# Vector-engine issue order of the second-half low-part splits in the pipelined modulation and first-projection loop

A Trainium2 kernel in Tile, reviewed for correctness before it was run.

## The reference

~~~python
import jax, jax.numpy as jnp
from jax import lax
import numpy as np
D_MODEL = 1024
BATCH = 1
SEQ = 1024
DEPTH = 1
N_BRANCH = 4
MIX = D_MODEL // 4
ML_HEADS = 4
ML_DH = MIX // ML_HEADS
ML_CHUNK = 64
GLA_HEADS = 4
GLA_DH = MIX // GLA_HEADS
GLA_RANK = 16
GLA_TAU = 16.0
GLA_CHUNK = 16
CONF_WIDTH = 31
SC_WIDTH = 3
FFN_WIDTH = 3
FFN_HIDDEN = ((8 * D_MODEL // 3 + 255) // 256) * 256
EPS = 1e-6
IN_SPLITS = (
    ("ml_q", MIX), ("ml_k", MIX), ("ml_v", MIX), ("ml_o", MIX),
    ("ml_i", ML_HEADS), ("ml_f", ML_HEADS),
    ("gla_q", MIX), ("gla_k", MIX), ("gla_v", MIX), ("gla_r", MIX), ("gla_a", GLA_RANK),
    ("conf", 2 * MIX),
    ("sc", 3 * MIX),
    ("gate", N_BRANCH * D_MODEL),
)
IN_WIDTH = sum(w for _, w in IN_SPLITS)
kernel_name = "hybrid_gated_mlstm_gla_conformer_shortconv_block"
def rms_norm(x, g):
    xf = x.astype(jnp.float32)
    y = xf * lax.rsqrt(jnp.mean(xf * xf, axis=-1, keepdims=True) + EPS)
    return (y * g.astype(jnp.float32)).astype(x.dtype)
def layer_norm(x, g, b):
    xf = x.astype(jnp.float32)
    mu = jnp.mean(xf, axis=-1, keepdims=True)
    xc = xf - mu
    y = xc * lax.rsqrt(jnp.mean(xc * xc, axis=-1, keepdims=True) + EPS)
    return (y * g.astype(jnp.float32) + b.astype(jnp.float32)).astype(x.dtype)
def head_rms_norm(t, g, n_heads):
    Bn, S, H, d = t.shape
    tf = t.astype(jnp.float32)
    y = tf * lax.rsqrt(jnp.mean(tf * tf, axis=-1, keepdims=True) + EPS)
    y = y * g.astype(jnp.float32).reshape(n_heads, d)
    return y.reshape(Bn, S, H * d)
def causal_dwconv(x, w):
    K, C = w.shape
    return lax.conv_general_dilated(
        x, w[:, None, :].astype(x.dtype), window_strides=(1,), padding=[(K - 1, 0)],
        dimension_numbers=("NWC", "WIO", "NWC"), feature_group_count=C)
def split_columns(proj):
    out = {}
    off = 0
    for name, width in IN_SPLITS:
        out[name] = proj[..., off:off + width]
        off += width
    return out
def split_heads(t, n_heads):
    return t.reshape(t.shape[:2] + (n_heads, t.shape[-1] // n_heads))
def to_chunks(t, L):
    Bn, S, H = t.shape[:3]
    t = t.reshape((Bn, S // L, L, H) + t.shape[3:])
    return jnp.moveaxis(t, (1, 3), (0, 2))
def from_chunks(t):
    NC, Bn, H, L = t.shape[:4]
    t = jnp.moveaxis(t, (0, 2), (1, 3))
    return t.reshape((Bn, NC * L, H) + t.shape[4:])
def mlstm_chunked(q, k, v, i_pre, f_pre):
    f32 = jnp.float32
    Bn, S, H, Dk = q.shape
    Dv = v.shape[-1]
    L = ML_CHUNK
    xs = (to_chunks(q.astype(f32) * (Dk ** -0.5), L), to_chunks(k.astype(f32), L),
          to_chunks(v.astype(f32), L), to_chunks(i_pre.astype(f32), L),
          to_chunks(jax.nn.log_sigmoid(f_pre.astype(f32)), L))
    causal = jnp.tril(jnp.ones((L, L), dtype=bool))
    def step(carry, chunk):
        C, n, m = carry
        qc, kc, vc, ic, fc = chunk
        b = jnp.cumsum(fc, axis=-1)
        logD = jnp.where(causal, b[..., :, None] - b[..., None, :] + ic[..., None, :], -jnp.inf)
        g = b + m[..., None]
        mt = jnp.maximum(g, jnp.max(logD, axis=-1))
        w_inter = jnp.exp(g - mt)
        qk = jnp.einsum('bhtd,bhsd->bhts', qc, kc) * jnp.exp(logD - mt[..., None])
        num = (w_inter[..., None] * jnp.einsum('bhtd,bhde->bhte', qc, C)
               + jnp.einsum('bhts,bhse->bhte', qk, vc))
        den = w_inter * jnp.einsum('bhtd,bhd->bht', qc, n) + jnp.sum(qk, axis=-1)
        h = num / jnp.maximum(jnp.abs(den), jnp.exp(-mt))[..., None]
        bL = b[..., -1]
        a = bL[..., None] - b + ic
        m_new = jnp.maximum(bL + m, jnp.max(a, axis=-1))
        w = jnp.exp(a - m_new[..., None])
        decay = jnp.exp(bL + m - m_new)
        C = decay[..., None, None] * C + jnp.einsum('bhs,bhsd,bhse->bhde', w, kc, vc)
        n = decay[..., None] * n + jnp.einsum('bhs,bhsd->bhd', w, kc)
        return (C, n, m_new), h
    init = (jnp.zeros((Bn, H, Dk, Dv), f32), jnp.zeros((Bn, H, Dk), f32), jnp.zeros((Bn, H), f32))
    _, h = lax.scan(step, init, xs)
    return from_chunks(h)
def gla_chunked(q, k, v, log_a):
    f32 = jnp.float32
    Bn, S, H, Dk = q.shape
    Dv = v.shape[-1]
    L = GLA_CHUNK
    xs = (to_chunks(q.astype(f32) * (Dk ** -0.5), L), to_chunks(k.astype(f32), L),
          to_chunks(v.astype(f32), L), to_chunks(log_a.astype(f32), L))
    causal = jnp.tril(jnp.ones((L, L), dtype=bool))
    def step(state, chunk):
        qc, kc, vc, lac = chunk
        b = jnp.cumsum(lac, axis=2)
        bL = b[:, :, -1:, :]
        q_dec = qc * jnp.exp(b)
        attn = jnp.where(causal, jnp.einsum('bhtd,bhsd->bhts', q_dec, kc * jnp.exp(-b)), 0.0)
        o = jnp.einsum('bhtd,bhde->bhte', q_dec, state) + jnp.einsum('bhts,bhse->bhte', attn, vc)
        k_dec = kc * jnp.exp(bL - b)
        state = jnp.exp(bL[:, :, 0, :])[..., None] * state + jnp.einsum('bhsd,bhse->bhde', k_dec, vc)
        return state, o
    _, o = lax.scan(step, jnp.zeros((Bn, H, Dk, Dv), f32), xs)
    return from_chunks(o)
def token_mixer(h, w_in, ml_i_bias, ml_f_bias, ml_norm_g, w_ml_out, gla_w_a2, gla_a_bias,
                gla_norm_g, w_gla_out, conf_dw_w, conf_dw_b, conf_ln_g, conf_ln_b, w_conf_out,
                conf_out_b, sc_dw_w, w_sc_out, merge_gate_b, w_o):
    Bn, S, _ = h.shape
    p = split_columns(h @ w_in)
    ml = mlstm_chunked(split_heads(p["ml_q"], ML_HEADS), split_heads(p["ml_k"], ML_HEADS),
                       split_heads(p["ml_v"], ML_HEADS), p["ml_i"] + ml_i_bias, p["ml_f"] + ml_f_bias)
    ml = head_rms_norm(ml, ml_norm_g, ML_HEADS).astype(h.dtype)
    y_ml = (ml * jax.nn.sigmoid(p["ml_o"])) @ w_ml_out
    log_a = jax.nn.log_sigmoid((p["gla_a"] @ gla_w_a2 + gla_a_bias).astype(jnp.float32)) / GLA_TAU
    gl = gla_chunked(split_heads(p["gla_q"], GLA_HEADS), split_heads(p["gla_k"], GLA_HEADS),
                     split_heads(p["gla_v"], GLA_HEADS), split_heads(log_a, GLA_HEADS))
    gl = head_rms_norm(gl, gla_norm_g, GLA_HEADS).astype(h.dtype)
    y_gla = (gl * jax.nn.silu(p["gla_r"])) @ w_gla_out
    a, g = jnp.split(p["conf"], 2, axis=-1)
    u = causal_dwconv(a * jax.nn.sigmoid(g), conf_dw_w) + conf_dw_b
    u = jax.nn.silu(layer_norm(u, conf_ln_g, conf_ln_b))
    y_conf = u @ w_conf_out + conf_out_b
    bg, cg, xv = jnp.split(p["sc"], 3, axis=-1)
    y_sc = (bg * causal_dwconv(cg * xv, sc_dw_w)) @ w_sc_out
    gates = jax.nn.sigmoid(p["gate"] + merge_gate_b).reshape(Bn, S, N_BRANCH, D_MODEL)
    merged = (gates[:, :, 0] * y_ml + gates[:, :, 1] * y_gla
              + gates[:, :, 2] * y_conf + gates[:, :, 3] * y_sc)
    return merged @ w_o
def conv_ffn(h, w_up, dw_w, w_down):
    u = causal_dwconv(h @ w_up, dw_w)
    a, v = jnp.split(u, 2, axis=-1)
    return (jax.nn.silu(a) * v) @ w_down
def setup_inputs(seed: int = 0) -> dict:
    key = jax.random.key(seed)
    keys = list(jax.random.split(key, 40))
    def nrm(shape, scale):
        return jax.random.normal(keys.pop(), shape, jnp.float32) * scale
    L = DEPTH
    D = D_MODEL
    return {
        "x": nrm((BATCH, SEQ, D), 1.0),
        "c": nrm((BATCH, D), 1.0),
        "ada_w": nrm((L, D, 6 * D), 0.5 * D ** -0.5),
        "ada_b": nrm((L, 6 * D), 0.02),
        "tm_pre_g": 1.0 + nrm((L, D), 0.05),
        "tm_post_g": 1.0 + nrm((L, D), 0.05),
        "cm_pre_g": 1.0 + nrm((L, D), 0.05),
        "cm_post_g": 1.0 + nrm((L, D), 0.05),
        "w_in": nrm((L, D, IN_WIDTH), D ** -0.5),
        "ml_i_bias": nrm((L, ML_HEADS), 0.1),
        "ml_f_bias": 3.0 + nrm((L, ML_HEADS), 0.5),
        "ml_norm_g": 1.0 + nrm((L, MIX), 0.05),
        "w_ml_out": nrm((L, MIX, D), MIX ** -0.5),
        "gla_w_a2": nrm((L, GLA_RANK, MIX), GLA_RANK ** -0.5),
        "gla_a_bias": nrm((L, MIX), 0.1),
        "gla_norm_g": 1.0 + nrm((L, MIX), 0.05),
        "w_gla_out": nrm((L, MIX, D), MIX ** -0.5),
        "conf_dw_w": nrm((L, CONF_WIDTH, MIX), CONF_WIDTH ** -0.5),
        "conf_dw_b": nrm((L, MIX), 0.02),
        "conf_ln_g": 1.0 + nrm((L, MIX), 0.05),
        "conf_ln_b": nrm((L, MIX), 0.02),
        "w_conf_out": nrm((L, MIX, D), MIX ** -0.5),
        "conf_out_b": nrm((L, D), 0.02),
        "sc_dw_w": nrm((L, SC_WIDTH, MIX), SC_WIDTH ** -0.5),
        "w_sc_out": nrm((L, MIX, D), MIX ** -0.5),
        "merge_gate_b": nrm((L, N_BRANCH * D), 0.02),
        "w_o": nrm((L, D, D), D ** -0.5),
        "ffn_w_up": nrm((L, D, 2 * FFN_HIDDEN), D ** -0.5),
        "ffn_dw_w": nrm((L, FFN_WIDTH, 2 * FFN_HIDDEN), FFN_WIDTH ** -0.5),
        "ffn_w_down": nrm((L, FFN_HIDDEN, D), FFN_HIDDEN ** -0.5),
    }
def reference(x, c, ada_w, ada_b, tm_pre_g, tm_post_g, cm_pre_g, cm_post_g, w_in, ml_i_bias,
              ml_f_bias, ml_norm_g, w_ml_out, gla_w_a2, gla_a_bias, gla_norm_g, w_gla_out,
              conf_dw_w, conf_dw_b, conf_ln_g, conf_ln_b, w_conf_out, conf_out_b, sc_dw_w,
              w_sc_out, merge_gate_b, w_o, ffn_w_up, ffn_dw_w, ffn_w_down):
    c_act = jax.nn.silu(c)
    for l in range(DEPTH):
        mod = (c_act @ ada_w[l] + ada_b[l])[:, None, :]
        sh_t, sc_t, g_t, sh_c, sc_c, g_c = jnp.split(mod, 6, axis=-1)
        h = rms_norm(x, tm_pre_g[l]) * (1.0 + sc_t) + sh_t
        y = token_mixer(h, w_in[l], ml_i_bias[l], ml_f_bias[l], ml_norm_g[l], w_ml_out[l],
                        gla_w_a2[l], gla_a_bias[l], gla_norm_g[l], w_gla_out[l], conf_dw_w[l],
                        conf_dw_b[l], conf_ln_g[l], conf_ln_b[l], w_conf_out[l], conf_out_b[l],
                        sc_dw_w[l], w_sc_out[l], merge_gate_b[l], w_o[l])
        x = x + g_t * rms_norm(y, tm_post_g[l])
        h = rms_norm(x, cm_pre_g[l]) * (1.0 + sc_c) + sh_c
        y = conv_ffn(h, ffn_w_up[l], ffn_dw_w[l], ffn_w_down[l])
        x = x + g_c * rms_norm(y, cm_post_g[l])
    return x
_drawn_inputs = setup_inputs
def setup_inputs(seed=0):
    import zlib
    import numpy as np
    out = dict(_drawn_inputs(seed))
    spreads = {}
    factors = {'tm_post_g': 3.828,
     'cm_pre_g': 2.903,
     'cm_post_g': 3.894,
     'ml_i_bias': 64.0,
     'ml_norm_g': 8.0,
     'gla_a_bias': 8.0,
     'gla_norm_g': 8.0,
     'conf_dw_b': 8.0,
     'conf_ln_g': 8.0,
     'conf_ln_b': 40.845,
     'conf_out_b': 29.215,
     'merge_gate_b': 8.0}
    for name, (base, spread) in spreads.items():
        noise = np.random.default_rng([zlib.crc32(name.encode()), seed]).standard_normal(out[name].shape)
        drawn = base * np.exp(spread * noise) if base else spread * noise
        out[name] = __import__('jax').numpy.asarray(drawn.astype(out[name].dtype))
    for name, factor in factors.items():
        out[name] = (out[name] * factor).astype(out[name].dtype)
    return out
~~~

## The kernel before

This version passed the check below.

Parts that the change does not touch are left out, as marked.

~~~python
from contextlib import ExitStack
import numpy as np
import concourse.bass as bass
import concourse.tile as tile
from concourse import mybir
from concourse._compat import with_exitstack
F32 = mybir.dt.float32
F32R = mybir.dt.float32r
U32 = mybir.dt.uint32
AF = mybir.ActivationFunctionType
ALU = mybir.AluOpType
AX = mybir.AxisListType
P = 128
S = 1024
D = 1024
HS = 512
KT = D // P
NB = 4
MIX = 256
HEADS = 4
DH = 64
NCH = S // P
CONF_W = 31
EARLY = 16
EP = (3, 2, 2)
# ... lines 26 to 28 left out
FIN_POOL = ((0, 1, 2), (0, 2))
W3 = 4
NX = 4
W0 = 14
N_FIRST = 8
W_POOL = (3,)
ML_RATE = 1.3
C_RATE = 0.45
LE = 3
LN = (4, 5)
VL = 8
C_TURN = 9
C_RATE2 = 0.85
GLA_RATE = 2.0
IN_ORDER = {"P": "G", "G": "G", "E": "", "O": "", "F": "", "W": "T"}
POOL_LO = range(8)
FFN = 2816
NF = FFN // P
EPS = 1e-6
TAU = 16.0
OFF = dict(q=0, k=256, v=512, o=768, i=1024, f=1028, gq=1032, gk=1288, gv=1544, gr=1800, ga=2056,
           ca=2072, cg=2328, sb=2584, sc=2840, sx=3096, gate=3352)
PROJ = ["sc", "sx", "sb", "ca", "cg", "q", "k", "v", "o", "gq", "gk", "gv", "gr"]
TILE_OF = {"misc": 0}
for _n, _nm in enumerate(PROJ):
    TILE_OF[_nm] = 1 + 2 * _n
NPROJ = 1 + 2 * len(PROJ)
PCOL = {}
# ... lines 57 to 62 left out
NPAR = _c
def pack(inputs):
# ... lines 65 to 68 left out
    def halves(w):
        return ktiles(w).reshape(P, 2, 4 * P).transpose(1, 0, 2)
    x = np.ascontiguousarray(f["x"][0].T.reshape(KT, P, S).transpose(1, 0, 2))
    ada = g("ada_w")
    ada_t = np.ascontiguousarray(ada.T).reshape(48, P, D)
    ada_k = ada[:, 4 * P:8 * P].reshape(KT, P, 4, P).transpose(2, 1, 0, 3).reshape(4, P, D)
    ada_a = np.stack([ada_t[8:16], np.concatenate([ada_t[0:4], ada_k])])
    ccol = f["c"].reshape(KT, P).T
    ada_b = ada_t[16:].reshape(16, 2, P, D).transpose(0, 2, 1, 3)
    w_in = g("w_in")
# ... lines 79 to 94 left out
    wb = np.stack(wb)
    wo = np.stack([halves(g("w_o")[:, P * n:P * n + P]) for n in range(KT)])
    wu = np.stack([halves(g("ffn_w_up")[:, P * n:P * n + P]) for n in range(2 * NF)])
    wd = g("ffn_w_down").reshape(NF, P, 2, HS).transpose(0, 2, 1, 3)
# ... lines 99 to 125 left out
def trunk_layer(ctx: ExitStack, tc: tile.TileContext, I, out, dump=None, stop=None):
# ... lines 127 to 137 left out
    V, A, G, T = (InOrder(e, n) for e, n in ((nc.vector, "V"), (nc.scalar, "A"), (nc.gpsimd, "G"), (nc.tensor, "T")))
    sb = ctx.enter_context(tc.tile_pool(name="sb", bufs=1))
    dr = ctx.enter_context(tc.tile_pool(name="dr", bufs=1, space=bass.MemoryType.DRAM))
# ... lines 141 to 143 left out
    def new(tag, shape, dt=F32, bufs=1, pool=sb):
        uid[0] += 1
        return pool.tile(shape, dt, tag=tag, name=f"{tag}_{uid[0]}", bufs=bufs)
    c4 = lambda shape=(P, S): new("c4", list(shape), bufs=4)
    def pool(name):
        st = ctx.enter_context(ExitStack())
        return st, st.enter_context(tc.tile_pool(name=name, bufs=1))
    mgp, mgpool = pool("mgp")
    pb_ = ctx.enter_context(tc.tile_pool(name="pb", bufs=1, space=bass.MemoryType.PSUM))
# ... lines 153 to 155 left out
    HH = (slice(0, HS), slice(HS, S))
    xt = new("mg", [P, KT, S], pool=mgpool)
    cbc = new("mi", [P, D])
    cth = c4()
    nc.sync.dma_start(cbc, I["c"][0].partition_broadcast(P))
    ada = [new(t, [P, 4, D]) for t in ("T1", "T2", "T4")]
    ada_sc = [ada[k // 4][:, k % 4, :] for k in range(KT)]
    ada_sh = [ada[2][:, k, :] for k in range(4)]
    xload = lambda k: nc.sync.dma_start(xt[:, k, :], I["x"][:, k, :])
    scload = lambda k: nc.sync.dma_start(ada_sc[k], I["ada_a"][0, k])
    scload(0)
    ccol = new("ccol", [P, 2, KT], pool=mgpool)
    nc.scalar.dma_start(ccol[:, 0], I["ccol"])
    par = new("par", [P, NPAR])
    cst = new("cst", [P, 2, P])
    umask = new("umask", [P, P], U32)
    a2 = new("a2", [96, MIX])
    ident, neg = cst[:, 0, :], cst[:, 1, :]
    one = new("one", [P, 1])
    V.memset(one, 1.0)
    ones = one.broadcast_to([P, P])
    zer = new("zer", [P, 1])
    V.memset(zer, 0.0)
    def pc(nm, n=0, w=1):
        o = PCOL[nm][0] + n
        return par[:, o:o + w]
    bdm = new("bdm", [P, 2])
    V.memset(bdm, 0.0)
    V.memset(bdm[0:DH, 0:1], 0.125)
    V.memset(bdm[DH:P, 1:2], 0.125)
    last = [None]
    def rstd_cols(ssq, n, scale, eng=None, dst=None):
        e = eng or G
        w = new("rs", [P, 4, 32], bufs=2)
        v, s, r, t = (w[:, i, 0:n] for i in range(4))
        V.tensor_scalar(v, ssq, scale, EPS, ALU.mult, ALU.add)
        A.activation(s, v, AF.Sqrt)
        last[0] = V.reciprocal(r, s).ins
        e.tensor_tensor(t, r, r, ALU.mult)
        e.tensor_tensor(t, t, v, ALU.mult)
        e.tensor_scalar(t, t, -0.5, 1.5, ALU.mult, ALU.add)
        last[0] = e.tensor_tensor(r if dst is None else dst, r, t, ALU.mult).ins
        return r if dst is None else dst
    def col_sums(src, n):
        ps = mps()
        for j in range(n):
            pe_last[0] = T.matmul(ps[:, j:j + 1], src[:, j * P:(j + 1) * P], one, start=True, stop=True).ins
        return ps[:, 0:n]
    def rows_bc(r, n, ps):
        for a in range(n):
            pe_last[0] = T.matmul(ps[:, a * P:(a + 1) * P], r[:, a:a + 1].broadcast_to([P, P]), ident,
                                  start=True, stop=True).ins
    def rows_dma(cols, n, dst, pool):
        ps = mps()
        T.transpose(ps[0:n, 0:P], cols, ident)
        rt = new("rt", [8, P], pool=pool)
        V.tensor_copy(rt[0:n], ps[0:n, 0:P])
        d = new(f"drow{uid[0]}", [n * P], pool=dr)
        nc.sync.dma_start(d.rearrange("(a p) -> a p", p=P), rt[0:n])
        nc.sync.dma_start(dst, d.partition_broadcast(P))
    vl, hl, pe_last = [None], [None], [None]
    def split(src, hi, lo, eng=None, bias=None):
        if bias is None:
            hl[0] = A.copy(hi, src).ins
            vl[0] = (eng or V).tensor_tensor(lo, src, hi.bitcast(F32), ALU.subtract).ins
        else:
            A.activation(hi, src, AF.Identity, bias=bias)
            last[0] = V.scalar_tensor_tensor(lo, src, bias, hi.bitcast(F32), ALU.add, ALU.subtract).ins
    def wsplit(src, eng=None):
        hi = new("wh", [P, HS], F32R, bufs=4)
        lo = new("wl", [P, HS], F32R, bufs=4)
        split(src, hi, lo, eng)
        return hi, lo
    def wslab(ap, eng=None):
        raw = new("wr", [P, HS], bufs=3)
        nc.sync.dma_start(raw, ap)
        return wsplit(raw, eng)
    BT = dict([("11", "B11"), ("12", "T3"), ("22", "B22"), ("T1", "T1"), ("T2", "T2"), ("T3", "T3"),
               ("T4", "T4")])
    BM, lm = {}, [None]
    def new_bm(*names):
        for nm in names:
            if nm == "21":
                ts = [new("B21", [P, HS], F32R, bufs=8) for _ in range(8)]
                BM[nm] = [(ts[2 * kk], ts[2 * kk + 1]) for kk in range(4)]
            else:
                t = new(BT[nm], [P, 2, 4, HS], F32R)
                BM[nm] = [(t[:, 0, kk, :], t[:, 1, kk, :]) for kk in range(4)]
    def h_split(nm, kk, src, eng=None, bias=None):
        split(src, *BM[nm][kk], eng, bias)
    def prod(ps, w, nm, start):
        hi, lo = w
        for kk in range(4):
            bh, bl = BM[nm][kk]
            ws = slice(kk * P, (kk + 1) * P)
            T.matmul(ps, hi[:, ws], bh, start=(start and kk == 0), stop=False, skip_group_check=not start)
            T.matmul(ps, hi[:, ws], bl, start=False, stop=False, skip_group_check=not start)
            lm[0] = T.matmul(ps, lo[:, ws], bh, start=False, stop=(kk == 3), skip_group_check=not start).ins
    def combos(kk, b11, b12, b21, b22):
        tt = {}
        tm = [c4((P, 2, HS)), c4((P, 2, HS))]
        for nm, a_, b_ in (("T1", b12, b11), ("T2", b22, "T1"), ("T3", b22, b12), ("T4", "T2", b21)):
            tt[nm] = tm[len(tt) // 2][:, len(tt) % 2, :]
            (V if nm == "T4" else G).tensor_tensor(tt[nm], tt.get(a_, a_) if isinstance(a_, str) else a_,
                                                   tt[b_] if isinstance(b_, str) else b_, ALU.subtract)
            h_split(nm, kk, tt[nm])
    wz = new("one16", [P, HS], mybir.dt.bfloat16)
    V.memset(wz, 0.0)
    def warm_up(n):
        ps = mps()
        for _ in range(n):
            T.matmul(ps, wz[:, 0:P], wz, start=True, stop=True)
    A.activation(new("rs", [P, 4, 32], bufs=2)[:, 0, 0:1], one, AF.Tanh)
    for hs in HH:
        A.activation(cth[:, hs], cbc[:, hs], AF.Tanh, scale=0.5)
        V.scalar_tensor_tensor(cbc[:, hs], cth[:, hs], 1.0, cbc[:, hs], ALU.add, ALU.mult)
    A.activation(ccol[:, 1], ccol[:, 0], AF.Tanh, scale=0.5)
    V.scalar_tensor_tensor(ccol[:, 0], ccol[:, 1], 1.0, ccol[:, 0], ALU.add, ALU.mult)
    tc.keep_in_program_order(A.activation(new("rs", [P, 4, 32], bufs=2)[:, 0, 0:1], one, AF.Sqrt))
    warm_up(W0)
    def par_cst():
        nc.sync.dma_start(par, I["par"])
        nc.scalar.dma_start(cst, I["cst"])
        nc.scalar.dma_start(umask, I["umask"])
        for r in (64, 80):
            nc.scalar.dma_start(a2[r:r + 16, :], I["a2"])
    mod = new("mod", [P, 48])
    sx = new("sx", [P, NCH])
    rbc = new("rbc", [P, S], pool=mgpool)
    new_bm("11", "12", "21", "22")
    X = lambda k, h: BM[("11", "12", "21", "22")[2 * (k // 4) + h]][k % 4]
    std = [[mps(), mps()] for _ in range(3)]
    dps = mps()
    pre = new("pre", [P, 3, KT], pool=mgpool)
    sw = {}
    pin = tc.keep_in_program_order
    def std_w(q_):
        for i in range(3):
            std_slab(i, q_)
    def std_slab(i, q_):
        ap = I["wp"][TILE_OF[("cg", "ca", "misc")[i]], q_]
        if i < 2:
            sw[i, q_] = wslab(ap, G)
            return
        raw, hi = new("wr", [P, HS], bufs=3), new("wh", [P, HS], F32R, bufs=4)
        nc.sync.dma_start(raw, ap)
        A.copy(hi, raw)
        twin = lambda t: t.rearrange("p (k m) -> p k m", k=4)[:, :, 32:56]
        G.tensor_tensor(twin(hi), twin(raw), twin(hi.bitcast(F32)), ALU.subtract)
        sw[i, q_] = hi, None
    def std_k(i, k, hs=(0, 1)):
        hi, lo = sw[i, k // 4]
        parts = ((hi, 0), (hi, 1), (lo, 0))[0:2 if i == 2 else 3]
        for j, (w, s) in enumerate(parts):
            for h in hs:
                T.matmul(std[i][h], w[:, k % 4 * P:(k % 4 + 1) * P], X(k, h)[s], start=(k == 0 and j == 0),
                         stop=(k == KT - 1 and j == len(parts) - 1))
    par_cst()
    std_slab(0, 0)
    for hs in HH:
        nc.sync.dma_start(xt[:, 0, hs], I["x"][:, 0, hs])
    loads_at = {0: ("x1", "s1"), 1: ("x2", "s2"), 2: ("x3", "s3"), 3: ("x4", "x5", "s4"), 4: ("x6", "w", "x7", "s5"),
                5: ("s6", "s7", "h0", "h1"), 6: ("h2", "h3", "h4", "h5", "h6", "h7")}
    sqs_at = {1: (1,), 2: (2,), 3: (3,), 4: (4, 5), 5: (6, 7)}
    sqs = {}
    def more(k):
        for w in loads_at.get(k, ()):
            if w == "w":
                std_w(1)
            elif w[0] == "h":
                if w == "h4":
                    t = new("T1", [P, 4, D])
                    ada_sh.extend(t[:, i, :] for i in range(4))
                i = int(w[1])
                nc.sync.dma_start(ada_sh[i], I["ada_a"][1, i])
            else:
                (xload if w[0] == "x" else scload)(int(w[1]))
    def square(k):
        sqs[k] = c4()
        for hs in (HH[1], HH[0]):
            A.activation(sqs[k][:, hs], xt[:, k, hs], AF.Square)
    def lo0(k):
        hi, lo = X(k, 0)
        return pin(V.scalar_tensor_tensor(lo, xt[:, k, HH[0]], mod[:, 8 + k:9 + k], hi.bitcast(F32), ALU.mult,
                                          ALU.subtract)).ins
    def dot(k):
        if k == 0:
            pin(V.scalar_tensor_tensor(pre[:, 1], pc("ada_b", 8, 8), 1.0, pc("tm_pre", 0, 8), ALU.add, ALU.mult))
        w0 = ada_sc[k]
        pin(V.scalar_tensor_tensor(w0, w0, 0.5, cbc, ALU.mult, ALU.mult, accum_out=pre[:, 0, k:k + 1]))
        A.activation(mod[:, 8 + k:9 + k], pre[:, 0, k:k + 1], AF.Identity, bias=pre[:, 1, k:k + 1],
                     scale=pc("tm_pre", k))
    def scaled(k):
        sc = mod[:, 8 + k:9 + k]
        x1 = xt[:, k, HH[1]]
        hi0 = A.activation(X(k, 0)[0], xt[:, k, HH[0]], AF.Copy, scale=sc).ins
        if k == 0:
            with tc.issue_after(hi0):
                square(0)
        A.activation(x1, x1, AF.Copy, scale=sc)
        hi1, lo1 = X(k, 1)
        A.copy(hi1, x1)
        x1s.append((lo1, x1, hi1))
        if k == 0:
            for i in (1, 2):
                with tc.issue_after(hi0):
                    std_slab(i, 0)
            more(0)
    x1s = []
    for k in range(KT):
        if k:
            more(k)
        for j in sqs_at.get(k, ()):
            square(j)
        dot(k)
        scaled(k)
        if k == 0:
            lo0(0)
        for j in sqs_at.get(k, ()):
            pin(V.tensor_tensor(sqs[0], sqs[0], sqs[j], ALU.add))
        if k == 6:
            pcs = dps[:, 16:16 + NCH]
            for j in range(NCH):
                pe_last[0] = T.matmul(pcs[:, j:j + 1], sqs[0][:, j * P:(j + 1) * P], one, start=True, stop=True).ins
            pin(V.tensor_copy(sx, pcs))
            rw = new("rs", [P, 4, 32], bufs=2)
            rv, rs_, r0, rt = (rw[:, i, 0:NCH] for i in range(4))
            pin(V.tensor_scalar(rv, sx, 1.0 / D, EPS, ALU.mult, ALU.add))
            A.activation(rs_, rv, AF.Sqrt)
        if k == 7:
            pin(V.reciprocal(r0, rs_))
            pin(V.tensor_tensor(rt, r0, r0, ALU.mult))
            pin(V.tensor_tensor(rt, rt, rv, ALU.mult))
            pin(V.tensor_scalar(rt, rt, -0.5, 1.5, ALU.mult, ALU.add))
            pin(V.tensor_tensor(r0, r0, rt, ALU.mult))
            with tc.high_priority():
                for h in range(2):
                    ps = mps()
                    rows_bc(r0[:, 4 * h:4 * h + 4], 4, ps)
                    A.copy(rbc[:, HH[h]], ps)
        if k:
            lo0(k)
        pin(V.tensor_tensor(x1s[k][0], x1s[k][1], x1s[k][2].bitcast(F32), ALU.subtract))
        if k == 0:
            for h in range(2):
                for i in range(3):
                    std_k(i, k, (h,))
        else:
            with tc.issue_after(pe_last[0]) if k == 7 else ExitStack():
                if k == 7:
                    std_k(2, 6)
                for i in range(2 if k == 6 else 3):
                    std_k(i, k)
    hpar = new("hpar", [P, 64])
    mgbh, shd = hpar[:, 0:32], hpar[:, 44:48]
    xh = lambda k, h: xt[:, k, HH[h]]
    bias = lambda k: mod[:, k:k + 1]
    def normed(k, h, eng=V):
        if h == 0:
            pin(V.scalar_tensor_tensor(xh(k, h), xh(k, h), mod[:, 8 + k:9 + k], rbc[:, HH[h]], ALU.mult, ALU.mult))
        else:
            eng.tensor_tensor(xh(k, h), xh(k, h), rbc[:, HH[h]], ALU.mult)
    los = []
    def split0(k):
        hi, lo = BM["11" if k < 4 else "21"][k % 4]
        los.append(pin(V.scalar_tensor_tensor(lo, xh(k, 0), bias(k), hi.bitcast(F32), ALU.add, ALU.subtract)).ins)
    def shift(k):
        w1 = ada_sh[k]
        if k < 4:
            pin(V.scalar_tensor_tensor(w1, w1, 1.0, cbc, ALU.mult, ALU.mult, accum_out=pre[:, 2, k:k + 1]))
        else:
            for kt in range(KT):
                T.matmul(dps[:, k:k + 1], w1[:, kt * P:(kt + 1) * P], ccol[:, 0, kt:kt + 1], start=(kt == 0),
                         stop=(kt == KT - 1))
        A.activation(bias(k), pre[:, 2, k:k + 1] if k < 4 else dps[:, k:k + 1], AF.Identity,
                     bias=pc("ada_b", k), scale=0.5)
    cgca = [[new("s2" + "abcd"[2 * i + h], [P, HS]) for h in range(2)] for i in range(2)]
    mi = c4()
    def evict():
        for h in range(2):
            for i in range(2):
                V.tensor_tensor(cgca[i][h], std[i][h], rbc[:, HH[h]], ALU.mult)
            V.tensor_tensor(mi[:, HH[h]], std[2][h], rbc[:, HH[h]], ALU.mult)
    for i in range(4, KT):
        shift(i)
    for k in range(KT):
        if k % 4 == 0:
            if k:
                split0(3)
                with tc.issue_after(los[3]):
                    evict()
            if k == 0:
                for i in range(4):
                    shift(i)
        sh = bias(k)
        normed(k, 0)
        A.activation(BM["11" if k < 4 else "21"][k % 4][0], xh(k, 0), AF.Identity, bias=sh)
        if k % 4:
            split0(k - 1)
    split0(KT - 1)
    V.tensor_tensor(shd, mod[:, 4:8], mod[:, 0:4], ALU.subtract)
    def shift_part():
        shr = [mps(), mps()]
        for h in range(2):
            rows_bc(mod[:, 4 * h:4 * h + 4], 4, shr[h])
        for i in range(3):
            w = c4()
            nc.sync.dma_start(w, I["wt"][i])
            for h in range(2):
                V.scalar_tensor_tensor(w[:, HH[h]], w[:, HH[h]], 1.0, shr[h], ALU.mult, ALU.mult,
                                       accum_out=sbp[:, h, i:i + 1])
        V.tensor_tensor(sbias, sbp[:, 0], sbp[:, 1], ALU.add)
        V.tensor_scalar(hpar[:, 43:44], sbias[:, 0:1], 0.5, None, ALU.mult)
    sbias = hpar[:, 40:43]
    sbp = hpar[:, 48:54].rearrange("p (a b) -> p a b", a=2)
    def operands():
        t2 = [t[:, i, :] for t in (c4((P, 2, HS)), c4((P, 2, HS))) for i in range(2)]
        for kk in range(4):
            normed(kk, 1, G)
            with tc.issue_after(los[4 + kk]):
                normed(kk + 4, 1)
            G.tensor_tensor(xh(kk, 0), xh(kk, 1), xh(kk, 0), ALU.subtract)
            G.tensor_tensor(t2[kk], xh(kk + 4, 1), xh(kk, 0), ALU.subtract)
            yield
        new_bm("T2")
        for kk in range(4):
            h_split("T2", kk, t2[kk], bias=bias(kk + 4))
            if kk % 2:
                yield
        new_bm("T1")
        for kk in range(4):
            h_split("T1", kk, xh(kk, 0), G)
            G.tensor_tensor(xh(kk, 1), xh(kk + 4, 1), xh(kk, 1), ALU.subtract)
            V.tensor_tensor(xh(kk + 4, 0), t2[kk], xh(kk + 4, 0), ALU.subtract)
            if kk % 2:
                yield
        new_bm("T3")
        for kk in range(4):
            h_split("T3", kk, xh(kk, 1), bias=shd[:, kk:kk + 1])
            if kk % 2:
                yield
        new_bm("T4")
        for kk in range(4):
            h_split("T4", kk, xh(kk + 4, 0), G)
        new_bm("22")
        for kk in range(4):
            h_split("22", kk, xh(kk + 4, 1), bias=bias(kk + 4))
        yield
    room = {"wr": 3, "wx": 0, "B21": 0}
    held = {}
    def slab(ap=None, tag=None):
        tag = tag or max(room, key=lambda t: room[t])
        assert room[tag]
        room[tag] -= 1
        t = new(tag, [P, HS], bufs=dict(wr=3, wx=NX, B21=8)[tag], pool=mx if tag == "wx" else sb)
        held[id(t)] = (t, tag)
        if ap is not None:
            nc.sync.dma_start(t, ap)
        return t
    def free(*ts):
        for t in ts:
            room[held.pop(id(t))[1]] += 1
    def tsplit(t, eng=None):
        w = wsplit(t, eng)
        free(t)
        return w
    dz = new("dz", [16, P, 2, HS], pool=dr)
    wnext = []
    def gate_first(n, p, following=None):
        def fetch(n, p, q_):
            wnext.append(tsplit(slab(I["wg"][8 * n + 2 * p, q_])))
        if not wnext:
            fetch(n, p, 0)
            fetch(n, p, 1)
        t = c4((P, 2, HS))
        ps = mps()
        prod(ps, wnext.pop(0), "11", True)
        if following:
            fetch(*following, 0)
        A.copy(t[:, 0, :], ps)
        yield
        prod(ps, wnext.pop(0), "21", False)
        if following:
            fetch(*following, 1)
        A.copy(t[:, 1, :], ps)
        nc.sync.dma_start(dz[4 * n + p], t)
        yield
    order = [(n, p) for n in (3, 2, 0, 1) for p in range(4)]
    og = operands()
    first = order[0:N_FIRST]
    todo = [(n, p, q_) for q_ in range(2) for n, p in first]
    accs, t = [], []
    def fetch_first():
        if todo:
            eng = G if 2 * N_FIRST - len(todo) in W_POOL else V
            n, p, q_ = todo.pop(0)
            wnext.append(tsplit(slab(I["wg"][8 * n + 2 * p, q_]), eng))
    fetch_first()
    for q_ in range(2):
        for i, (n, p) in enumerate(first):
            if q_ == 0:
                accs.append(mps())
            if i % 2 == 0:
                t = c4((P, 2, HS))
            prod(accs[i], wnext.pop(), ("11", "21")[q_], q_ == 0)
            fetch_first()
            A.copy(t[:, i % 2, :], accs[i])
            nc.sync.dma_start(dz[4 * n + p, :, q_, :], t[:, i % 2, :])
            next(og, None)
    for _ in og:
        pass
    shift_part()
    for h in range(2):
        A.activation(cgca[0][h], cgca[0][h], AF.Tanh, scale=0.5, bias=hpar[:, 43:44])
        V.tensor_scalar(cgca[1][h], cgca[1][h], sbias[:, 1:2], None, ALU.add)
        V.scalar_tensor_tensor(cgca[0][h], cgca[0][h], 1.0, cgca[1][h], ALU.add, ALU.mult)
    V.tensor_scalar(mi, mi, sbias[:, 2:3], None, ALU.add)
    dmi = new("dmi", [64, S], pool=dr)
    nc.sync.dma_start(dmi, mi[0:64, :])
    V.tensor_scalar(mgbh, pc("mgb", 0, 32), 0.5, None, ALU.mult)
    V.tensor_scalar(hpar[:, 32:34], pc("mlg", 0, 2), 0.5, None, ALU.mult)
    V.tensor_scalar(hpar[:, 34:36], pc("glag", 0, 2), 0.5, None, ALU.mult)
    V.tensor_scalar(hpar[:, 36:38], pc("clg", 0, 2), 0.5, None, ALU.mult)
    V.tensor_scalar(hpar[:, 38:40], pc("clb", 0, 2), 0.5, None, ALU.mult)
    if stop == "A":
        return
    mgp.close()
    ordered[0] = IN_ORDER["P"]
    mxp, mx = pool("mxp")
    s1 = lambda shape=(P, MIX): new("s1", list(shape), bufs=5, pool=mx)
    p4 = lambda shape: new("p4", list(shape), bufs=2, pool=mx)
    big = lambda t, shape: new(t, shape, pool=mx)
    room.update(wx=NX)
    pend, bgs, bgc = [], [], []
    def flush():
        while pend:
            pend.pop(0)()
    owed = [0.0, 0.0]
    def pull(rate=1.0, crate=0.0):
        for i, (gens, r) in enumerate(((bgs, rate), (bgc, crate))):
            owed[i] += r
            while owed[i] >= 1.0:
                owed[i] -= 1.0
# ... lines 599 to 666 left out
    PAD = CONF_W - 1
# ... lines 668 to 956 left out
    SB, NSB = 32, P // 32
# ... lines 958 to 1094 left out
    exp_, ex = pool("exp")
    merged = new("mg", [P, KT, S], pool=mgpool)
    room.update(wx=0, B21=8)
    modp = new("modp", [P, 2, 32], pool=ex)
# ... lines 1099 to 1211 left out
    MH = []
# ... lines 1213 to 1219 left out
    for h in range(2):
        for d in range(KT - 2):
            mh_split(d, HH[h])
        with tc.high_priority():
            tanh(*prev[:2], *prev[4:], HH[h])
            gate_out(*prev, (h,))
        for d in range(KT - 2, KT):
            mh_split(d, HH[h])
    dump("mg", merged)
# ... lines 1229 to 1232 left out
    fzp, fz = pool("fz")
    dx1 = new("dx1", [P, KT, S], pool=dr)
    y = new("mg", [P, KT, S], pool=mgpool)
    xs_n = [0]
    def x_slab(d, o, n):
# ... lines 1238 to 1241 left out
    def out_norm(t0, n):
# ... lines 1243 to 1246 left out
        sxy = c4((P, n))
        for d in range(KT):
            pg = mps()
            ps = pg[:, 0:n]
            for q_ in range(2):
                hi, lo = wslab(I["wo"][d, q_])
                for kk in range(4):
                    k = 4 * q_ + kk
                    for i, (w, s) in enumerate(((hi, 0), (hi, 1), (lo, 0))):
                        lm[0] = T.matmul(ps, w[:, kk * P:(kk + 1) * P], MH[k][:, s, o],
                                         start=(k == 0 and i == 0), stop=(k == KT - 1 and i == 2)).ins
            g1 = mod[:, 16 + d:17 + d]
            sq = ss if d == 0 else c4((P, 2, n))
# ... lines 1260 to 1265 left out
            xy = sxy if d == 0 else xr
            eng = V if d == KT - 1 else G
            eng.tensor_tensor(xy, xr, y[:, d, o], ALU.mult)
            if d:
# ... lines 1270 to 1291 left out
        bcs = [bct[:, 0, :], bct[:, 1, :]]
        for d in range(KT):
            yd = y[:, d, o]
            xr = x_slab(d, o, n)
# ... lines 1296 to 1315 left out
    def wpair(src, early=False, eng=None):
        i = 0 if early else wn[0] % 10
        wn[0] += 1 - early
        if i < 4:
            hi = new("wh", [P, HS], F32R, bufs=4)
            lo = new("wl", [P, HS], F32R, bufs=4)
        else:
            hi = new("fh", [P, HS], F32R, bufs=6, pool=ff)
            lo = new("fl", [P, HS], F32R, bufs=6, pool=ff)
        split(src, hi, lo, eng)
        return hi, lo
    def raw_w(ap, early=False):
        i = 0 if early else wn[1] % 7
# ... lines 1329 to 1348 left out
    n0, n1, ep = out_norm(0, HS), out_norm(HS, HS), early_products()
    for _ in range(KT):
        next(n0)
    for m in N01:
        for _ in range(m):
            next(n1)
        next(n0)
    for _ in range(KT - sum(N01)):
        next(n1)
        next(n0)
# ... lines 1359 to 1450 left out
    NK = NF // 2
# ... lines 1452 to 1555 left out
    for d in range(4):
        V.tensor_tensor(us[d], ps1[d], us[d], ALU.add)
        V.tensor_tensor(c22[d], c22[d], us[d], ALU.add)
        add_sq(1, c22[d], False, V)
    xo = {1: r2[0:KT], 0: g22[0:KT]}
    for h in (1, 0):
        for d in range(KT):
            load(xo[h][d], dx1[:, d, HH[h]])
    y1, y0 = c12 + c22, c11 + us
# ... lines 1565 to 1596 left out
    QH = HS // 2
    QS = (slice(0, QH), slice(QH, HS))
# ... lines 1599 to 1660 left out
_OUTS = [((1, S, D), "float32")]
def kernel(**inputs):
# ... lines 1663 to 1666 left out
    for name, a in pack(inputs).items():
        arrays[f"in_{name}_dram"] = a
        I[name] = nc.dram_tensor(f"in_{name}_dram", a.shape, mybir.dt.from_np(a.dtype), kind="ExternalInput").ap()
    out = nc.dram_tensor("out_0_dram", (P, KT, S), F32, kind="ExternalOutput").ap()
# ... lines 1671 to 1676 left out
~~~

## The change

In the loop over the eight feature tiles, the Vector engine computes the low part of the second token half (`lo1`) from a high part that ScalarE produces late in the same trip. The change gives that subtraction its own function and issues it one trip later, after the next tile's `dot(k)` and before `scaled(k)`. The in-order Vector queue can then start the next modulation dot product instead of waiting for ScalarE's last copy. The final trip still computes its own low part in place, so all eight are produced.

~~~diff
--- before.py
+++ after.py
@@ -361,14 +361,19 @@
                 with tc.issue_after(hi0):
                     std_slab(i, 0)
             more(0)
     x1s = []
+    def lo1(k):
+        lo, x1, hi = x1s[k]
+        pin(V.tensor_tensor(lo, x1, hi.bitcast(F32), ALU.subtract))
     for k in range(KT):
         if k:
             more(k)
         for j in sqs_at.get(k, ()):
             square(j)
         dot(k)
+        if k:
+            lo1(k - 1)
         scaled(k)
         if k == 0:
             lo0(0)
         for j in sqs_at.get(k, ()):
@@ -394,9 +399,10 @@
                     rows_bc(r0[:, 4 * h:4 * h + 4], 4, ps)
                     A.copy(rbc[:, HH[h]], ps)
         if k:
             lo0(k)
-        pin(V.tensor_tensor(x1s[k][0], x1s[k][1], x1s[k][2].bitcast(F32), ALU.subtract))
+        if k == KT - 1:
+            lo1(k)
         if k == 0:
             for h in range(2):
                 for i in range(3):
                     std_k(i, k, (h,))
~~~

## The check

The check is the build for the chip, then a run in the instruction-level simulator with its race detector on. The run must end, and the outputs must be finite and agree with the reference within bounds. The ways it can end:

A. it passes
B. a data race: two accesses to the same memory (SBUF, PSUM or DRAM) that nothing orders, a PSUM bank conflict among them
C. a semaphore race: a wait that different increments can meet, or an increment or clear that is not ordered with a wait and can change what the wait sees
D. deadlock or hang: instructions wait on each other for ever, whether the build finds the cycle, the simulator stops, or the run times out
E. NaN or inf turns up in an output or on the way
F. wrong values: finite, but they differ from the reference by more than the check allows
G. a read of memory that was never written or still holds another tile's data, or an access out of bounds
H. the build refuses the kernel: no space, an operand or instruction that the hardware rules do not allow, or a check of the builder such as low-precision accumulation
I. the chip stops the program with an error

## The review, before the run

**Indices of the moved call.** `x1s` gets one entry per `scaled(k)`. `lo1(k - 1)` in trip k finds entry k-1, and `if k == KT - 1: lo1(k)` covers entry 7. Each of the eight low parts is written exactly once. The source `xt[:, k, HH[1]]` is not changed again until `normed`, after the loop, so the late subtraction reads the right values.

**Who reads the low part.** The destination is `X(k, 1)[1]`. Its only reader is `std_k`, whose `parts = ((hi, 0), (hi, 1), (lo, 0))` gives one matmul per `i` with `X(k, h)[1]` as the moving operand. The change does not move the `std_k` calls. They still stand at the end of trip k, while the write for k = 0..6 now stands in trip k+1.

Trip 0:
- `scaled(0)` writes `hi0`, scales `x1` and writes `hi1`.
- `lo0(0)` writes `X(0,0)[1]`.
- The new condition `if k == KT - 1` is false, so nothing writes `X(0,1)[1]`.
- `for h in range(2): for i in range(3): std_k(i, k, (h,))` runs. With h = 0 everything is present. With h = 1, i = 0, the j = 0 matmul reads `hi1`, which is written. The j = 1 matmul reads `X(0,1)[1]`, which is not.
- In trip 1, after `dot(1)`, `lo1(0)` writes those bytes.

Dependencies follow the order of the code. The matmul therefore has no earlier writer to wait for. The later subtraction becomes a write after a read and must wait for the matmul. No reordering can rescue it, because that edge forces the wrong order.

**What the bytes hold.** `X(0,1)` lies in `BM["12"]`, tag `T3`, allocated by `new_bm("11", "12", "21", "22")`. The earlier `ada` tiles take `T1`, `T2` and `T4`, so this is the first `T3` tile. `A.copy(hi1, x1)` has already given it a slot, so the build need not object. Its low plane `t[:, 1, 0, :]` has never been written, and the simulator holds NaN there. For k = 4..6 the same applies to the first `B22` tile.

**Count.** Trips 0 to 5 each have three such matmuls. Trip 6 has two, since `range(2 if k == 6 else 3)` leaves out i = 2. That makes 20 reads ahead of their writes. The postponed `std_k(2, 6)` in trip 7 follows `lo1(6)` and is sound, as is all of k = 7. If the read is not stopped, NaN accumulates into `std[i][1]`. `evict()` then carries it into `cgca` and `mi`, and so into the convolution branch and the gates of the recurrent branches.

**Could the matmuls be deferred?** The engine wrapper's body is not shown. However, `T.matmul(...).ins` is read at once elsewhere, so calls return a real instruction immediately. `issue_after` adds only an ordering edge, and only at k = 7.

**Race.** The matmul and the later subtraction touch the same bytes, but the write-after-read edge orders them. The PSUM accumulators in `std` and their start and stop flags are untouched.

**Deadlock.** `lo1(0)` waits for `std_k(·, 0)`. Those matmuls need only slabs, `hi0`, `lo0(0)` and `hi1`, all earlier in the code. `lo0(1)` is pinned after `lo1(0)`, and `std_k(·, 1)` follows it. No cycle forms. `std_w(1)` comes after trip 3, so the `wh` and `wl` slots are released as before.

**Build rules.** Shapes, dtypes and engines of the subtraction are unchanged.

**Numerics.** If the memory happened to hold zeros, the `hi * lo1` term would be dropped and the result would only lose accuracy. With NaN there, the unwritten read comes first.

The least trust belongs to `std_k(i, k, (h,))` at k = 0 with h = 1. The remaining doubt is whether the simulator names the unwritten read or the NaN it produces.

Chances: A 3%, B 3%, C 1%, D 3%, E 23%, F 4%, G 60%, H 2%, I 1%.

Forecast: G

## The result

The version read memory that it had not written, or went out of bounds.

~~~text
RuntimeError: Attempt to read data for sbuf tensor T3_23_119 (id: 27) accessed memory that's uninitialized
~~~

## The repair

A later version passed the same check. Against the failing version:

~~~diff
--- before.py
+++ after.py
@@ -359,26 +359,38 @@
         if k == 0:
             for i in (1, 2):
                 with tc.issue_after(hi0):
                     std_slab(i, 0)
             more(0)
     x1s = []
     def lo1(k):
         lo, x1, hi = x1s[k]
         pin(V.tensor_tensor(lo, x1, hi.bitcast(F32), ALU.subtract))
+    def std_at(k):
+        if k == 0:
+            for h in range(2):
+                for i in range(3):
+                    std_k(i, k, (h,))
+        else:
+            with tc.issue_after(pe_last[0]) if k == 7 else ExitStack():
+                if k == 7:
+                    std_k(2, 6)
+                for i in range(2 if k == 6 else 3):
+                    std_k(i, k)
     for k in range(KT):
         if k:
             more(k)
         for j in sqs_at.get(k, ()):
             square(j)
         dot(k)
         if k:
             lo1(k - 1)
+            std_at(k - 1)
         scaled(k)
         if k == 0:
             lo0(0)
         for j in sqs_at.get(k, ()):
             pin(V.tensor_tensor(sqs[0], sqs[0], sqs[j], ALU.add))
         if k == 6:
             pcs = dps[:, 16:16 + NCH]
             for j in range(NCH):
                 pe_last[0] = T.matmul(pcs[:, j:j + 1], sqs[0][:, j * P:(j + 1) * P], one, start=True, stop=True).ins
@@ -396,28 +408,19 @@
             with tc.high_priority():
                 for h in range(2):
                     ps = mps()
                     rows_bc(r0[:, 4 * h:4 * h + 4], 4, ps)
                     A.copy(rbc[:, HH[h]], ps)
         if k:
             lo0(k)
         if k == KT - 1:
             lo1(k)
-        if k == 0:
-            for h in range(2):
-                for i in range(3):
-                    std_k(i, k, (h,))
-        else:
-            with tc.issue_after(pe_last[0]) if k == 7 else ExitStack():
-                if k == 7:
-                    std_k(2, 6)
-                for i in range(2 if k == 6 else 3):
-                    std_k(i, k)
+            std_at(k)
     hpar = new("hpar", [P, 64])
     mgbh, shd = hpar[:, 0:32], hpar[:, 44:48]
     xh = lambda k, h: xt[:, k, HH[h]]
     bias = lambda k: mod[:, k:k + 1]
     def normed(k, h, eng=V):
         if h == 0:
             pin(V.scalar_tensor_tensor(xh(k, h), xh(k, h), mod[:, 8 + k:9 + k], rbc[:, HH[h]], ALU.mult, ALU.mult))
         else:
             eng.tensor_tensor(xh(k, h), xh(k, h), rbc[:, HH[h]], ALU.mult)
~~~

## Which parts matter

Each of these was run through the same check:

- only the part of the repair at lines 368 to 368 (from `for k in range(KT):`) of the failing version: read memory that it had not written, or went out of bounds, as before

## Why

The change moved the writer of an operand and left its readers where they were. Before it, each trip ended with the subtraction into `x1s[k][0]`, which is the low plane `X(k, 1)[1]`, followed by the `std_k` matmuls that read that plane. After it, the end of the trip has only `if k == KT - 1: lo1(k)`, and the other seven writes come from `lo1(k - 1)` one trip later. The `std_k` calls for trip k stayed at the end of trip k.

In trip 0, code order is:

1. `scaled(0)` writes `hi0`, scales `x1` and writes `hi1`.
2. `lo0(0)` writes `X(0, 0)[1]`.
3. `std_k(i, k, (h,))` runs for both halves. For h = 1 the part `(hi, 1)` reads `X(0, 1)[1]`, which nothing has written.
4. In trip 1, after `dot(1)`, `lo1(0)` writes it.

Tile takes dependencies in code order. The matmul has no earlier writer to wait for, and the later write waits for the matmul instead.

The tool names `T3_23_119`. `BT` maps `"12"` to `"T3"`, and `X(k, 1)` selects `"12"` for k = 0 to 3, so the tile is the expected one. The only other `T3` tile shown comes from `new_bm("T3")` in `operands()`, many `new` calls later, so it would carry a far larger number than 23. The k = 0 slice of the tile's high plane was already written by `A.copy(hi1, x1)`, so the tile had its slot, and the failure came at the read in the run and not in the build. The slice that the matmul reads, `t[:, 1, 0, :]` in the low plane, was unwritten.

Counted over the loop, there are 20 such early reads: three in each of trips 0 to 5 and two in trip 6. Twelve fall in `T3` and eight in `B22`. The first in code order is at k = 0, h = 1, i = 0. The message gives neither trip nor instruction, so that exact matmul is inferred.

The repair puts the matmul block into `std_at(k)`. It calls `std_at(k - 1)` directly after `lo1(k - 1)`, and `std_at(k)` directly after `lo1(k)` in the last trip. The old block is deleted. Every low plane is now written before its first reader in code order, so Tile makes the reader wait for the writer. This cures the fault rather than hiding it: no memset was added, and the postponed `lo1` is kept. The special cases for k = 0, 6 and 7 moved unchanged; `std_k(2, 6)` still follows the trip-7 edge.

The part run alone, at line 368, adds the definition of `std_at` and calls nothing. It failed as before, as it should: the definition is only support. The calls and the removal of the old block do the work, though no run tries them separately. Putting the subtraction back at the end of each trip would restore the version that passed.

The evidence does not show what values the version would have produced had the read been allowed.

## On a chip

It would very probably do harm on a chip: nothing in the code holds the matmul back until `lo1` has run, so the `hi * lo` term would use whatever bytes that SBUF held, and the error would flow into `cgca` and `mi`. This rests on the code; no page or run shown says what unwritten SBUF holds on the chip, so the size of the error is unknown.

## The review in hindsight

The review found the fault and chose the right letter. The deciding step was to list the readers of the moved write and compare their place in the trip: "The change does not move the `std_k` calls. They still stand at the end of trip k, while the write for k = 0..6 now stands in trip k+1." It then traced trip 0 down to the h = 1, j = 1 matmul and named the tag `T3`, which the tool confirmed.

It also noted that the write of `hi1` had already given the tile its slot, which fits the build raising no objection. The doubt it left open, between an unwritten read and the NaN that follows, was settled by the run in favour of the read.

Its argument that matmuls cannot be deferred leaned on a wrapper whose body is left out. It was marked as such, and the outcome agrees with it.

## What to carry to other kernels

When a write is postponed by one loop trip, list every reader of its destination and check that each one still comes later in code order. Under Tile a reader placed before its writer gets no wait for that write; the pair becomes a write after a read, and the wrong order is enforced. A tile with two planes can look initialised because one was written, so check the exact slice that is read. Move the consumers along with the producer, including the first and last trips.
